# A change to a kernel

A Trainium2 kernel in raw Bass. Each change is traced through the code before it is run; then its result is given, and at the end why.

## The inputs

From the reference program:

~~~python
D_MODEL = 1024
BATCH = 1
SEQ = 256
DEPTH = 2
N_MIXERS = 2
N_A = (DEPTH + 1) // 2
N_B = DEPTH // 2
EPS = 1e-6
A_HEADS = 4
A_DQK = D_MODEL // 8
A_DV = D_MODEL // 4
A_CHUNK = 64
A_TOK = 2 * A_HEADS * A_DQK + 2 * A_HEADS * A_DV + 2 * A_HEADS
B_HEADS = 16
B_KV_HEADS = 2
B_GROUP = B_HEADS // B_KV_HEADS
B_HD = D_MODEL // 16
B_WINDOW = 128
B_BLOCK = 128
B_TOK = (B_HEADS + 2 * B_KV_HEADS) * B_HD
ROT_DIM = B_HD // 4
ROPE_THETA = 500000.0
N_MEM = 256
M_HEADS = 4
M_HD = D_MODEL // 8
M_Q = M_HEADS * M_HD
A_IN = A_TOK + M_Q
B_IN = B_TOK + M_Q
A_OUT = A_HEADS * A_DV + M_Q
B_OUT = B_HEADS * B_HD + M_Q
D_FF = 256 * ((8 * D_MODEL // 3 + 255) // 256)
DEPTH_2 = 1
CHUNK = 64
SSD_EXPAND = 2
SSD_INNER = SSD_EXPAND * D_MODEL
SSD_HEAD_DIM = 64
SSD_HEADS = SSD_INNER // SSD_HEAD_DIM
SSD_GROUPS = 4
SSD_HPG = SSD_HEADS // SSD_GROUPS
SSD_STATE = 128
SSD_CONV = 4
SSD_XBC = SSD_INNER + 2 * SSD_GROUPS * SSD_STATE
SCONV_DIM = D_MODEL
SCONV_K = 3
def setup_inputs(seed=0):
    out = dict(first_inputs(seed))
    for name, value in second_inputs(seed + 1).items():
        if name != "x":
            out[name + "_2"] = value
    return out
def setup_inputs(seed=0):
    import zlib
    import numpy as np
    out = dict(_drawn_inputs(seed))
    spreads = {}
    factors = {'mem_norm_g': 8.0,
     'ffn2_norm_g': 2.892,
     'xa_q_norm_g': 8.0,
     'xa_k_norm_g': 8.0,
     'a_h_norm_g': 3.782,
     'b_q_norm_g': 8.0,
     'b_k_norm_g': 8.0,
     'b_sinks': 200.0,
     'ssd_conv_b_2': 30.692,
     'norm_mix_w_2': 3.495,
     'd_skip_2': 57.0,
     'ssd_norm_w_2': 41.845,
     'norm_ffn_w_2': 5.353}
    for name, (base, spread) in spreads.items():
        noise = np.random.default_rng([zlib.crc32(name.encode()), seed]).standard_normal(out[name].shape)
        drawn = base * np.exp(spread * noise) if base else spread * noise
        out[name] = __import__('jax').numpy.asarray(drawn.astype(out[name].dtype))
    for name, factor in factors.items():
        out[name] = (out[name] * factor).astype(out[name].dtype)
    return out
~~~

## The kernel

This version passes the check below. Parts that the changes do not touch are left out, as marked.

~~~python
from contextlib import ExitStack
import concourse.bass as bass
import numpy as np
from concourse import mybir
F32 = mybir.dt.float32
F32R = mybir.dt.float32r
I32 = mybir.dt.int32
ALU = mybir.AluOpType
ACT = mybir.ActivationFunctionType
AXX = mybir.AxisListType.X
P = 128
T = 256
# ... lines 13 to 34 left out
    def at(self, step):
        return self.known[step] if self.known else 1
# ... lines 37 to 58 left out
    add("aproj", "d" * 8)
    add("sconv", "ggg" * 4)
    add("sproj", "dddd")
    add("w_o", "dddd")
    add("ffn4", ffn)
    return first, opens
def build(nc, a, out, known=None):
    U, OPENS = plan_units()
    NU = len(OPENS)
    fills = [sum(OPENS[v] for v in range(u + 1) if v % RING == u % RING) for u in range(NU)]
    counts = {e: Count((known or {}).get(e)) for e in ("vec", "act", "pe", "pool", "root")}
    vec, act_, pe_, pool_, root_ = (counts[e] for e in ("vec", "act", "pe", "pool", "root"))
    with ExitStack() as ctx:
        def sb(name, shape, dt=F32):
            return ctx.enter_context(nc.sbuf_tensor(name, shape, dt))
        def sem(name):
            return ctx.enter_context(nc.semaphore(name))
        w_raw = sb("w_raw", [P, RING, UNIT])
        w_hi = sb("w_hi", [P, RING, UNIT], F32R)
        w_lo = sb("w_lo", [P, RING, UNIT], F32R)
        x = sb("x", [P, 2, D])
        xg_hi = sb("xg_hi", [P, DT, T], F32R)
        xg_lo = sb("xg_lo", [P, DT, T], F32R)
        y_hi = sb("y_hi", [P, 16, T], F32R)
        y_lo = sb("y_lo", [P, 16, T], F32R)
        rstd = sb("rstd", [P, T])
        r2 = sb("r2", [P, T])
        norms = sb("norms", [P, 12])
        ssq, rn_v, rn_y, rn_t, rcol = norms[:, 0:4], norms[:, 4:6], norms[:, 6:8], norms[:, 8:10], norms[:, 10:12]
        ident = sb("ident", [P, P])
# ... lines 89 to 99 stand in the diff
        sinks = sb("sinks", [P, 16])
        inv_freq = sb("inv_freq", [P, 1])
        gain_qk = sb("gain_qk", [P, 2])
        gain_b = sb("gain_b", [P, 2])
        rope = band[:, 384:896].rearrange("p (k t) -> p k t", t=T)
        small = sb("small", [P, 64])
        mem_k = sb("mem_k", [P, 4, T])
        mem_v = sb("mem_v", [P, 2, 512])
        scr = sb("scr", [P, 14336])
        ps = ctx.enter_context(nc.psum_tensor("ps", [P, 8, 512], F32))
        STAT = 7
        def KB(at, size):
            return scr[:, int(at * 256):int((at + size) * 256)]
        def tiles(ap, n=T):
            return ap.rearrange("p (k t) -> p k t", t=n)
        rows, early = tiles(KB(12, 1.5), P), KB(13.5, 0.5)[0:24]
        pos = KB(39, 1).bitcast(I32)
        sq_out = tiles(KB(0, 8), D)
        gate_s, h_s = tiles(KB(8, 2)), tiles(KB(10, 2))
        memin = tiles(KB(24, 8), D)
        fin_gain, x_gain, yout = KB(12, 4), tiles(KB(16, 8), D), tiles(KB(24, 8), D)
        w_landed = [sem(f"w_landed{s}") for s in range(RING)]
        w_rounded = sem("w_rounded")
        w_split = sem("w_split")
        w_used = sem("w_used")
        drained = [sem(f"drained{b}") for b in range(RING)]
        loaded = sem("loaded")
        gain_loaded = sem("gain_loaded")
        x_loaded, mem_loaded = sem("x_loaded"), [sem(f"mem_loaded{q}") for q in range(4)]
        piece_landed = {(u, j): sem(f"piece_landed{u}{j}") for u, n in ((0, 4), (1, 2)) for j in range(n)}
        stored = sem("stored")
        rows_stored = sem("rows_stored")
# ... lines 132 to 140 left out
        vec_done, act_done, pe_done, pool_done = (sem(n) for n in ("vec_done", "act_done", "pe_done", "pool_done"))
# ... lines 142 to 190 left out
        def col(name, k=0):
            tile, at = GAIN[name]
            return cols[:, tile, at + k:at + k + 1]
# ... lines 194 to 217 left out
            return (xg_hi, xg_lo) if n else (y_hi, y_lo)
        nth = {int(p[0][3:]): k for k, p in enumerate(q for q in PHASES if q[0].startswith("ffn"))}
        a_q, a_k = tiles(KB(0, 4)), tiles(KB(4, 4))
        a_vt, a_v = tiles(KB(8, 8)), tiles(KB(16, 8), D)
        a_e, a_s = tiles(KB(24, 6), 384), tiles(KB(30, 6), 384)
        a_o = tiles(KB(36, 8))
        a_rows = tiles(KB(48, 8))
        GI, GF, GL, LOGF, CUM, GU, GM, GE = range(8)
        a_rden = tiles(KB(0, 4))
        a_h = tiles(KB(8, 8))
        a_hsq = tiles(KB(16, 8))
        u_col = small[:, 0:8]
        xq_a, xsq_a, p_a, pt_a = tiles(KB(44, 4)), tiles(KB(4, 4)), tiles(KB(16, 8)), tiles(KB(0, 8))
        m_stat, m_sum, m_inv, m_r, m_v, m_t = (small[:, 8 * k:8 * k + 8] for k in range(1, 7))
        b_x = tiles(KB(0, 10))
        b_kx = KB(10, 1)
        b_v = tiles(KB(11, 1), P)
        b_sqk, b_rv, b_ry, b_rt = (KB(at, 1) for at in (12, 13, 14, 15))
        b_sq = tiles(KB(36, 8), 512)
        b_sq_tiles = tiles(KB(36, 8))
        b_rows = KB(20, 1)[0:16]
        b_rot = tiles(KB(16, 4), 512)
        b_s = tiles(KB(24, 12), 384)
        b_pt = tiles(KB(36, 6), 384)
        B_STEPS = [(8, 1)] + [(2 * j, 2) for j in range(4)]
        xq_b, xsq_b, p_b, pt_b = tiles(KB(24, 4)), tiles(KB(28, 4)), tiles(KB(44, 8)), tiles(KB(28, 8))
        b_stat = sb("b_stat", [P, 5, 16, 2])
        b_r = sb("b_r", [P, 2, 16])
        b_rvt = small[:, 0:64]
# ... lines 247 to 257 stand in the diff
        s_zsq = tiles(KB(40, 4))
        g_v, g_y, g_t = KB(48, 2), KB(50, 2), KB(52, 2)
        s_gate = {("ga", tt): KB(16 + 4 * tt, 4) for tt in range(2)}
        s_gate.update({("gb", tt): g.rearrange("p a b -> p (a b)") for tt, g in enumerate((s_in, s_cv))})
        s_br = tiles(KB(32, 4), 512)
        s_merged = tiles(KB(36, 8), D)
        r_half = sb("r_half", [P, 2])
        def gate_bank(g, tt):
            return (4 + (U["ga"] + tt) % RING) if g == 0 else (2, 4 + (U["ga"] + 2) % RING)[tt]
        A_BANK, B_BANK = ((0, 3), (1, 2)), ((4, 5), (6, 7))
        ssd_small = sb("ssd_small", [P, 274])
        dt_bias, a_log = ssd_small[0:32, 0:1], ssd_small[0:32, 1:2]
        d_col, d_all = ssd_small[:, 2:18], ssd_small[:, 18:50]
        dt_col = ssd_small[:, 50:114]
        bias_col = ssd_small[:, 114:210]
        rise_col = ssd_small[:, 210:274].rearrange("p (b h) -> p h b", b=2)
        uses = [(kind, 4 * b + h) for kind, b in (("S", 0), ("S", 1), ("T", 0), ("T", 1), ("S", 2), ("S", 3), ("T", 2), ("T", 3))
                for h in range(4)]
        BANK = {use: 4 + (U["mixb"] + 4 + k) % RING for k, use in enumerate(uses)}
        BEFORE = {use: uses[k - 3] for k, use in enumerate(uses) if k > 2}
        def rot_bank(j):
            return ps[:, 2 + j % 2, :] if j else ps[:, STAT, :]
# ... lines 280 to 291 stand in the diff
        STEP_AT = {c: j for j, c in enumerate((9, 11, 12, 13, 15, 16, 17, 18))}
        GATED_AT = {12: (0,), 14: (1,), 15: (2,), 17: (3,), 20: (4, 5), 21: (6, 7)}
        SQUARED_AT = {13: (0,), 15: (1,), 16: (2,), 18: (3,), 21: (4, 5), 22: (6, 7)}
        def conv_tile(c):
            return 16 + 2 * c if c < 4 else 2 * (c - 4)
        def bank(u):
            return 4 + u % RING
        def wide(ap, n=2):
            return ap.unsqueeze(1).broadcast_to([ap.shape[0], n, ap.shape[1]])
        A_rows = nc.dram_tensor("ssd_decay_rows", (32, T), F32).ap()
        block = ctx.enter_context(nc.Block())
        @block.sync
        def _(sp):
            def load(u, src, i=0, split_cols=False):
                if isinstance(i, int) and u + 6 * i >= NU:
                    return
                if u >= RING:
                    sp.wait_ge(w_split, u - RING + 1 + 6 * i)
                raw = w_raw[:, u % RING, :]
                width = UNIT // len(src)
                for j, part in enumerate(src):
                    if split_cols:
                        dst = raw.rearrange("p (k c) -> p k c", k=4)[:, :, 256 * j:256 * j + 256]
                    else:
                        dst = raw[:, width * j:width * j + width].rearrange("p (k c) -> p k c", k=part.shape[1])
                    sp.dma_start(dst, part).then_inc(piece_landed[u, j] if u < 2 else w_landed[u % RING], 16)
            def ffn(f):
                u = U[f"ffn{f}"]
                def gate_up(v, i, n=0):
                    for half in range(2):
# ... lines 322 to 328 left out
                if f == 4:
                    sp.dma_start(fin_gain, a["final_norm_w_2"].partition_broadcast(P)).then_inc(fin_loaded, 16)
                with sp.Fori(0, (NI - 3) // 2) as n:
# ... lines 332 to 336 left out
            def small_inputs():
                sp.wait_ge(pool_done, pool_.at("rows 0"))
                for at, ap, n, tile in vec_rows[2:]:
                    w = ap.shape[1]
                    for c in range(0, P, w):
                        sp.dma_start(rows[at:at + n, tile, c:c + w], ap).then_inc(loaded, 16)
                for j in range(2):
                    sp.dma_start(gate_bias[:, j:j + 1], a["a_gate_b"][0][4 * j:4 * j + 4].unsqueeze(1)).then_inc(loaded, 16)
                for dst, src in ((dt_bias, a["dt_bias_2"]), (a_log, a["a_log_2"])):
                    sp.dma_start(dst, src[0].unsqueeze(1)).then_inc(loaded, 16)
                for dst, src in ((sinks[:, :], a["b_sinks"]), (d_all, a["d_skip_2"]), (pos, a["positions"])):
                    sp.dma_start(dst, src[0].partition_broadcast(P)).then_inc(loaded, 16)
                sp.dma_start(inv_freq[:, :], a["inv_freq"]).then_inc(loaded, 16)
            def mem():
                load(U["mem"], g_pieces(a["mem_w_kv"], 0))
                for j in (1, 2):
                    load(U["mem"] + j, g_src(a["mem_w_kv"], 256 * j))
                sp.dma_start(x[:, :, :], a["x"][0].rearrange("(k p) d -> p k d", p=P)).then_inc(x_loaded, 16)
                load(U["mem"] + 3, g_src(a["mem_w_kv"], 768))
            def mixa():
                for j, c in enumerate([A_GATES] + [256 * k for k in range(12)][:4] + [D + 256 * k for k in range(4)]
                                      + [A_TOK, A_TOK + 256] + [2 * D + 256 * k for k in range(4)]):
                    load(U["mixa"] + j, g_src(a["a_w_in"][0], c))
                for j in range(6):
                    load(U["mixa_out"] + j, d_src(a["a_w_out"][0], 256 * j))
            def mixb():
                for j, c in enumerate([B_TOK, B_TOK + 256, D] + [256 * k for k in range(4)]):
                    load(U["mixb"] + j, g_src(a["b_w_in"][0], c))
                for j, k in enumerate((4, 5, 0, 1, 2, 3)):
                    load(U["mixb_out"] + j, d_src(a["b_w_out"][0], 256 * k))
            def ssd():
                w = a["w_in_2"][0]
                load(U["dt"], g_src(w, SSD_DT))
                def decay_rows(j):
                    if j == 0:
                        sp.wait_ge(rows_stored, 16)
                    if j > 1:
                        sp.wait_ge(act_done, act_.at(f"S e {4 * j - 5} 1"))
                    sp.dma_start(a_slot(4 * j, 4), A_rows[4 * j:4 * j + 4, :].partition_broadcast(P)).then_inc(rows_landed[j % 2], 16)
                xbc = [SSD_XBC + 2048 + 256 * j for j in range(4)] + [SSD_XBC + 256 * j for j in range(4)]
                xz = [c + 256 * j for j in range(4) for c in (SSD_XBC + 1024, 0)]
                z = [1024 + 256 * j for j in range(4)]
                for c, at in enumerate(xbc + xz + z):
                    load(U["bc"] + c, g_src(w, at))
                    if c == 6:
                        sp.wait_ge(vec_done, vec.at("S A 1"))
                        sp.dma_start(A_rows, s_A).then_inc(rows_stored, 16)
                    if c in A_LOAD_AT:
                        decay_rows(A_LOAD_AT[c])
                for name, c in (("ga", SSD_GA), ("gb", SSD_GB)):
                    for j in range(4):
                        load(U[name] + j, row_src(w, 512 * (j % 2), c + 512 * (j // 2)))
                        if name == "ga" and 20 + j in A_LOAD_AT:
                            decay_rows(A_LOAD_AT[20 + j])
                for j in range(8):
                    load(U["aproj"] + j, row_src(a["w_ssd_proj_2"][0], 512 * (j % 4), 512 * (j // 4)))
                for j in range(4):
                    for k, c in enumerate((SSD_SC, SSD_SX, SSD_SB)):
                        load(U["sconv"] + 3 * j + k, g_src(w, c + 256 * j))
                for j in range(4):
                    load(U["sproj"] + j, row_src(a["w_sconv_proj_2"][0], 512 * (j % 2), 512 * (j // 2)))
                for j in range(4):
                    load(U["w_o"] + j, d_src(a["w_o_2"][0], 256 * j))
            for name, _, _ in PHASES:
                if name.startswith("ffn"):
                    ffn(int(name[3:]))
                elif name != "final":
                    {"mem": mem, "mixa": mixa, "mixb": mixb, "ssd": ssd}[name]()
            def store(tt, h):
                f = slice(512 * h, 512 * h + 512)
                sp.dma_start(out[0][tt * P:tt * P + P, f], yout[:, tt, f]).then_inc(stored, 16)
            sp.wait_ge(vec_done, vec.at("out 0 1"))
            store(0, 1)
            sp.wait_ge(act_done, act_.at("out 0 0"))
            store(0, 0)
            sp.wait_ge(vec_done, vec.at("out 1 1"))
            store(1, 1)
            sp.wait_ge(stored, 64)
        @block.gpsimd
        def _(pool):
            pool.memset(rows[:, :, :], 0.0).then_inc(pool_done, pool_("rows 0"))
            pool.memset(ones[:, :], 1.0).then_inc(pool_done, pool_("ones"))
            pool.memset(ident[:, :], 0.0).then_inc(pool_done, pool_("ident 0"))
            pool.wait_ge(pool_done, pool_.at("ident 0"))
            pool.affine_select(out=ident[:, :], in_=ident[:, :], compare_op=ALU.not_equal, fill=1.0, base=0,
                               pattern=[[-1, P]], channel_multiplier=1).then_inc(pool_done, pool_("ident"))
            def fill(dst, name, steps):
                pool.memset(dst, 0.0).then_inc(pool_done, pool_(name + " 0"))
# ... lines 425 to 434 left out
            fill(rotate[:, :], "rotate", [s for j in (0, B_HD) for s in (
                (rotate[:, j:j + 8], -1.0, -j - 8, [[-1, 8]], ALU.not_equal),
                (rotate[:, j + 8:j + 16], 1.0, -j, [[-1, 8]], ALU.not_equal))])
            fill(swap[:, :], "swap", [(swap[:, 0:64], 1.0, -64, [[-1, 64]], ALU.not_equal),
                                      (swap[:, 64:P], 1.0, 0, [[-1, 64]], ALU.not_equal)])
# ... lines 440 to 458 left out
            def weigh(j):
                for h in range(4 * j, 4 * j + 4):
                    pool.wait_ge(act_done, act_.at(f"S e {h} 2"))
                    pool.wait_ge(vec_done, vec.at(f"S CB {h // 8}"))
                    pool.tensor_tensor(e_slot(h), e_slot(h), s_cb[:, h // 8:h // 8 + 1], ALU.mult).then_inc(pool_done, pool_(f"S s {h}"))
            def ssd():
# ... lines 465 to 472 left out
                for c in range(24):
                    if c - 1 in STEP_AT:
                        weigh(STEP_AT[c - 1])
# ... lines 476 to 481 left out
        def _(act):
# ... lines 483 to 759 left out
            def ssd(n, gain):
# ... lines 761 to 781 left out
                def conv_silu(c):
# ... lines 783 to 785 left out
                    act.activation(s_x[:, t0:t0 + 2], s_cv[:, q:q + 2], ACT.Silu).then_inc(act_done, act_(f"S x {c}"))
# ... lines 787 to 790 left out
                def exps(j):
                    use("exp")
                    for h in range(4 * j, 4 * j + 4):
                        if h % 2 == 0:
                            act.wait_ge(vec_done, vec.at(f"S seg {h}"))
                            for i in (h, h + 1):
                                act.activation(e_slot(i)[:, 0, P:2 * P], a_slot(i)[:, 0, P:], ACT.Exp,
                                               bias=bias_col[:, 64 + i:65 + i]).then_inc(act_done, act_(f"S e {i} 1"))
                        for b in range(2):
                            e = e_slot(h)[:, 0, 2 * b * P:2 * b * P + P]
                            act.activation(e, e, ACT.Exp, bias=bias_col[:, 32 * b + h:32 * b + h + 1]).then_inc(act_done, act_(f"S e {h} {2 * b}"))
                for c in range(28):
# ... lines 803 to 805 left out
                    if c - 1 in STEP_AT and first:
                        exps(STEP_AT[c - 1])
# ... lines 808 to 813 left out
                    if c - 1 in STEP_AT and not first:
                        exps(STEP_AT[c - 1])
# ... lines 816 to 870 left out
            def z_square(i):
                act.wait_ge(vec_done, vec.at(f"S yz {i}"))
                act.activation(s_z[i], s_x[:, 2 * i:2 * i + 2], ACT.Square).then_inc(act_done, act_(f"S zsq {i}"))
            def high_tiles(ks):
                for k in ks:
                    act.wait_ge(vec_done, vec.at(f"S yn {k}"))
                    act.activation(y_hi[:, k], s_x[:, k], ACT.Copy).then_inc(act_done, act_(f"S hi {k}"))
# ... lines 878 to 917 left out
        def _(dve):
# ... lines 919 to 992 left out
            def evac(dst, u, i=0, scale=1.0, r=None):
                dve.wait_ge(w_used, u + 1 + 6 * i)
                dve.scalar_tensor_tensor(out=dst, in0=tiles(ps[:, bank(u), :]), scalar=scale, in1=wide(rstd[:, :] if r is None else r),
                                         op0=ALU.mult, op1=ALU.mult).then_inc(drained[u % RING], 1)
            def ffn(f, n, gain, factor):
# ... lines 998 to 1030 left out
                if f == 0:
                    next(extra)
                    dve.wait_ge(pe_done, pe_.at("vectors"))
                    dve.tensor_copy(cols[:, 0, N_EARLY:], ps[:, STAT, N_EARLY:P]).then_inc(vec_done, vec("cols 0"))
                    dve.tensor_copy(cols[:, 1:, :], ps[:, STAT, P:3 * P].rearrange("p (a b) -> p a b", a=2)).then_inc(vec_done, vec("cols"))
                    dve.wait_ge(vec_done, vec.at("cols"))
# ... lines 1037 to 1251 left out
                        dve.tensor_tensor(b_s[:, h % 8], ps[:, BANK["S", h], 0:384], window[:, :], ALU.add).then_inc(vec_done, vec(f"B s {h}"))
# ... lines 1253 to 1333 left out
            def ssd(n, gain, factor):
# ... lines 1335 to 1342 left out
                dve.wait_ge(vec_done, vec.at("S dt x"))
                dve.scalar_tensor_tensor(out=s_dtl, in0=s_dtx, scalar=-1.0, in1=s_dtx, op0=ALU.mult, op1=ALU.min).then_inc(vec_done, vec("S -abs"))
                for e in range(2):
                    dve.tensor_copy(d_col[64 * e:64 * e + 64], d_all[64 * e:64 * e + 64].rearrange("p (j e) -> p e j", e=2)[:, e]).then_inc(vec_done, vec(f"S d {e}"))
                dve.tensor_scalar(r_half[:, :], rcol, 0.5, None, ALU.mult).then_inc(vec_done, vec("S r half"))
                def dt_rows():
                    dve.wait_ge(act_done, act_.at("S softplus"))
                    dve.scalar_tensor_tensor(out=s_dt, in0=s_dtx, scalar=0.0, in1=s_dtl, op0=ALU.max, op1=ALU.add).then_inc(vec_done, vec("S dt"))
                    dve.wait_ge(vec_done, vec.at("S dt"))
                    dve.tensor_scalar(s_dA, s_dt, a_log, -1.0, ALU.mult, ALU.mult).then_inc(vec_done, vec("S dA"))
                    dve.wait_ge(vec_done, vec.at("S dA"))
                    for b in range(2):
                        blk = slice(b * P, b * P + P)
                        dve.tensor_tensor_scan(s_A[:, blk], ones[0:32, 0:1].broadcast_to([32, P]), s_dA[:, blk], 0.0, ALU.mult,
                                               ALU.add).then_inc(vec_done, vec(f"S A {b}"))
                    dve.wait_ge(vec_done, vec.at("S A 1"))
                    dve.tensor_scalar(s_nA, s_A, -1.0, None, ALU.mult).then_inc(vec_done, vec("S -A"))
                    dve.wait_ge(vec_done, vec.at("S -A"))
                    dve.tensor_scalar(s_cross[:, 0:P], s_nA[:, 0:P], s_A[:, P - 1:P], None, ALU.add).then_inc(vec_done, vec("S cross"))
                def taps(c, at):
                    q, k0 = 2 * (c % 2), U["bc"] + at
                    for tap_ in (2, 1, 0):
                        s = 3 - tap_
                        for t in range(2):
                            if tap_ == 2:
                                dve.wait_ge(act_done, act_.at(f"S tap {c} {t}"))
                                dve.wait_ge(drained[k0 % RING], fills[k0])
                            else:
                                dve.wait_ge(vec_done, vec.at(f"S tap{tap_ + 1} {c} {t}"))
                            dve.scalar_tensor_tensor(out=s_cv[:, q + t, s:], in0=s_in[:, q + t, 0:T - s], scalar=col(f"conv_w{tap_}", conv_tile(c) + t),
# ... lines 1373 to 1391 stand in the diff
                def skip(j):
                    for t in range(2):
                        k = 2 * j + t
                        dve.wait_ge(pe_done, pe_.at(f"S y {4 * j + 3}"))
                        dve.scalar_tensor_tensor(out=s_x[:, k], in0=s_x[:, k], scalar=d_col[:, k:k + 1], in1=ps[:, 2 + j % 2, t * T:t * T + T],
                                                 op0=ALU.mult, op1=ALU.add).then_inc(vec_done, vec(f"S y {k}"))
                def gate_z(i):
                    dve.wait_ge(act_done, act_.at(f"S z {i}"))
                    dve.wait_ge(vec_done, vec.at(f"S y {2 * i + 1}"))
                    dve.tensor_tensor(s_x[:, 2 * i:2 * i + 2], s_x[:, 2 * i:2 * i + 2], s_z[i], ALU.mult).then_inc(vec_done, vec(f"S yz {i}"))
                def group_root(i):
                    dve.wait_ge(pe_done, pe_.at(f"S zsum {4 * i + 3}"))
                    root(g_y, ps[:, STAT if i == 0 else 1, :], g_v, g_y, g_t, 1.0 / 512)
                def normed(ks):
                    for k in ks:
                        dve.scalar_tensor_tensor(out=s_x[:, k], in0=s_x[:, k], scalar=col("ssd_norm", k), in1=tiles(g_y)[:, k // 4 % 2],
                                                 op0=ALU.mult, op1=ALU.mult).then_inc(vec_done, vec(f"S yn {k}"))
                def lows(ks):
                    for k in ks:
                        dve.wait_ge(act_done, act_.at(f"S hi {k}"))
                        dve.tensor_tensor(y_lo[:, k], s_x[:, k], y_hi[:, k].bitcast(F32), ALU.subtract).then_inc(vec_done, vec(f"S lo {k}"))
                for c in range(28):
                    if c:
                        split(U["bc"] + c + 2)
                    if c == 1:
                        dt_rows()
                    if c == 4:
                        dve.wait_ge(pe_done, pe_.at("S cols"))
                        dve.tensor_copy(dt_col, ps[:, STAT, 0:64]).then_inc(vec_done, vec("S dt_col"))
                        dve.tensor_copy(ssd_small[:, 114:274], ps[:, STAT, 64:224]).then_inc(vec_done, vec("S bias_col"))
                    if c in (7, 8):
# ... lines 1423 to 1432 stand in the diff
                        gate_z(i)
                    if c in (21, 24):
                        group_root((c - 21) // 3)
                    if c == 22:
                        normed(range(0, 8))
                    if c == 23:
                        lows(range(0, 8))
                    if c == 24:
                        normed(range(8, 12))
                    if c == 25:
# ... lines 1443 to 1450 stand in the diff
                    elif c in Z_AT:
                        i = Z_AT[c]
                        if i > 5:
                            dve.wait_ge(act_done, act_.at(f"S x {i + 4}"))
                        evac(s_z[i], U["bc"] + c)
                for j in range(8):
                    k = U["aproj"] + j
                    split(k + 2)
                    if j % 4 == 3:
                        g = j // 4
                        for tt in range(2):
                            dve.wait_ge(w_used, k + 1)
                            dve.wait_ge(act_done, act_.at(f"S ga {g} {tt}"))
                            dve.scalar_tensor_tensor(out=s_merged[:, tt, 512 * g:512 * g + 512], in0=s_gate["ga", tt][:, 512 * g:512 * g + 512], scalar=1.0,
                                                     in1=ps[:, A_BANK[g][tt], :], op0=ALU.add, op1=ALU.mult).then_inc(vec_done, vec(f"S am {g} {tt}"))
                u = U["sconv"]
                dve.tensor_tensor(r2[:, :], rstd[:, :], rstd[:, :], ALU.mult).then_inc(vec_done, vec("S r2"))
                dve.wait_ge(vec_done, vec.at("S r2"))
                def conv_gated(j):
                    k, q = u + 3 * j, j % 2
                    dve.wait_ge(drained[(k + 2) % RING], fills[k + 2])
                    dve.wait_ge(vec_done, vec.at(f"S stap0 {j} 1"))
                    dve.tensor_tensor(sc_b[:, q], sc_b[:, q], sc_v[:, q], ALU.mult).then_inc(vec_done, vec(f"S sy {j}"))
                for j in range(4):
                    k, q = u + 3 * j, j % 2
                    split(k + 2)
                    if j:
                        conv_gated(j - 1)
                    evac(tiles(sc_c[:, q]), k, r=r2[:, :])
# ... lines 1480 to 1533 left out
            dve.memset(block_ones[:, :], 0.0).then_inc(vec_done, vec("block_ones 0"))
            dve.memset(head_rows[:, :, :], 0.0).then_inc(vec_done, vec("head_rows 0"))
            dve.wait_ge(vec_done, vec.at("head_rows 0"))
            for j in range(2):
                dve.memset(block_ones[64 * j:64 * j + 64, 64 * j:64 * j + 64], 1.0).then_inc(vec_done, vec(f"block_ones {j + 1}"))
# ... lines 1539 to 1545 left out
            dve.tensor_copy(cols[:, 0, 0:N_EARLY], ps[:, STAT, 0:N_EARLY]).then_inc(vec_done, vec("mem gain"))
# ... lines 1547 to 1613 left out
        def _(pe):
            def block_passes(dst, wsl, w_at, xh, xl, start, stop, inc=None):
                s = wsl
                hi, lo = w_hi[:, s, w_at:w_at + P], w_lo[:, s, w_at:w_at + P]
                pe.matmul(dst, hi, xh, start=start, stop=False, skip_group_check=True)
                pe.matmul(dst, hi, xl, start=False, stop=False, skip_group_check=True)
                last = pe.matmul(dst, lo, xh, start=False, stop=stop, skip_group_check=True)
                return last
            def row_passes(dst, xh, xl, s, at, start, stop, width=512):
                hi, lo = w_hi[:, s, at:at + width], w_lo[:, s, at:at + width]
                pe.matmul(dst, xh, hi, start=start, stop=False, skip_group_check=True)
                pe.matmul(dst, xh, lo, start=False, stop=False, skip_group_check=True)
                return pe.matmul(dst, xl, hi, start=False, stop=stop, skip_group_check=True)
# ... lines 1627 to 1661 left out
            def mem_turn_in(q):
                pe.wait_ge(mem_loaded[q], 16)
                for k in (2 * q, 2 * q + 1):
                    for tt in range(2):
                        last = pe.transpose(block_of(0, k)[:, tt * P:tt * P + P], memin[:, tt, k * P:k * P + P], ident[:, :])
# ... lines 1667 to 1693 left out
            def d_unit(u, it=0, Y=None, y0=0, start=False, norm=None, hidden=None):
# ... lines 1695 to 1697 left out
                for j, (tt, h) in enumerate(quarters(norm or 0)):
                    tok = slice(tt * P, tt * P + P)
                    if j == 3 and norm == len(PHASES) - 1:
                        pe.wait_ge(vec_done, vec.at("F partial"))
                        for c, dst in ((0, quarter(tt, h)[:, 0:256]), (256, ps[:, STAT, 0:256])):
                            for k in range(2):
                                last = row_passes(dst, yh[:, y0 + k, tok], yl[:, y0 + k, tok], s, k * D + 512 * h + c,
# ... lines 1705 to 1718 left out
            def turn(n, j):
# ... lines 1720 to 1722 left out
                for k in range(4 * h, 4 * h + 4):
                    last = pe.transpose(block_of(n, k)[:, tt * P:tt * P + P], x[:, tt, k * P:k * P + P], ident[:, :])
                if tt:
                    last.then_inc(turned, 1)
            def token_row(n):
                pe.wait_ge(rs_vec, root_.at(f"norm {n}") + 3)
                for tt in range(2):
                    last = pe.matmul(ps[:, STAT, tt * P:tt * P + P], rcol[:, tt:tt + 1].broadcast_to([P, P]), ident[:, :], start=True, stop=True)
                last.then_inc(stat_done, 1)
            def ffn(f, n):
# ... lines 1733 to 1737 left out
                if f == 0:
                    mem_values(u - 2)
                    pe.wait_ge(loaded, 16 * N_SMALL)
                    for tile in range(3):
                        last = pe.transpose(ps[:, STAT, tile * P:tile * P + P], rows[:, tile, :], ident[:, :])
                    last.then_inc(pe_done, pe_("vectors"))
                gate_up(u + 1, 1, norm=n)
                def hidden(i):
                    pe.wait_ge(ffn_h, 2 * (NI * nth[f] + i) + 2)
                    for fb in range(2):
                        for tt in range(2):
                            last = pe.transpose(ps[:, 6, fb * T + tt * P:fb * T + tt * P + P], h_s[:, tt, fb * P:fb * P + P], ident[:, :])
# ... lines 1750 to 1784 left out
            def mem_values(u):
                for mt in range(2):
                    for k in range(4):
                        evacuated(u + k // 2)
                        last = pe.transpose(ps[:, 2 + mt, k * P:k * P + P], tiles(KB(32, 4))[:, k, mt * P:mt * P + P], ident[:, :])
# ... lines 1790 to 1792 left out
            def selector(h, rows_=4):
                return ident[0:rows_, h:h + 1].broadcast_to([rows_, P])
# ... lines 1795 to 1806 left out
            def mem_turn(tag, p, base, free):
                free()
                for h in range(4):
                    for tt in range(2):
                        pe.wait_ge(vec_done, vec.at(f"{tag} m p {2 * h + tt}"))
                        for mt in range(2):
                            last = pe.transpose(half(base + h, mt)[:, tt * P:tt * P + P], p[:, 2 * h + tt, mt * P:mt * P + P], ident[:, :])
# ... lines 1814 to 1821 left out
            def mixa(n):
# ... lines 1823 to 1831 left out
                for tt in range(2):
                    last = pe.transpose(ps[:, STAT, 4 * tt:4 * tt + 4], g[:, GU, tt * P:tt * P + P], ident[0:4, 0:4])
# ... lines 1834 to 1846 left out
                for h in range(4):
                    pe.wait_ge(vec_done, vec.at(f"A s {h}"))
                    pe.matmul(ps[0:4, STAT, 0:T], head_rows[:, h, :], a_s[:, h, 0:T], start=h == 0, stop=False, skip_group_check=True)
                    last = pe.matmul(ps[0:4, STAT, P:T], head_rows[:, h, :], a_s[:, h, T:], start=False, stop=h == 3, skip_group_check=True)
# ... lines 1851 to 1853 left out
                for j in range(2):
# ... lines 1855 to 1860 left out
                    if j == 0:
                        evacuated(u + 8)
                        for b in range(4):
                            for k in range(4):
                                last = pe.transpose(ps[:, b, k * P:k * P + P], a_vt[:, 4 * (b % 2) + k, (b // 2) * P:(b // 2) * P + P], ident[:, :])
                        last.then_inc(pe_done, pe_("A v"))
                for h in range(4):
                    pe.wait_ge(act_done, act_.at("A v 3"))
                    for e in range(2):
                        c = h * T + e * P
                        pe.matmul(half(h, e), a_v[:, 0, c:c + P], a_s[:, h, 0:T], start=e == 0, stop=False, skip_group_check=True)
                        last = pe.matmul(half(h, e)[:, P:], a_v[:, 1, c:c + P], a_s[:, h, T:], start=False, stop=e == 1, skip_group_check=True)
# ... lines 1873 to 1900 left out
            def mixb(n):
                u, v = U["mixb"], U["mixb_out"]
                def pair(j):
# ... lines 1904 to 1910 left out
                    pe.matmul(rot_bank(j)[:, 0:w * T], rotate[:, :], b_x[:, t0:t0 + w].rearrange("p a b -> p (a b)"), start=True,
# ... lines 1912 to 1934 left out
                def turn_probs(b):
                    for h in range(4 * b, 4 * b + 4):
                        bank_free("T", h)
                        pe.wait_ge(vec_done, vec.at(f"B p {h} 1"))
                        for o in (0, P, 2 * P):
                            last = pe.transpose(ps[:, BANK["T", h], o:o + P], b_s[:, h % 8, o:o + P], ident[:, :])
                        last.then_inc(pe_done, pe_(f"B pT {h}"))
                def values(b):
                    if b:
                        pe.wait_ge(vec_done, vec.at(f"B lo {b - 1}"))
                    for h in range(4 * b, 4 * b + 4):
# ... lines 1946 to 1951 left out
                        pe.matmul(o[:, P:], b_v[:, 0, vh], pt[:, P:2 * P], start=True, stop=False, skip_group_check=True)
                        last = pe.matmul(o[:, P:], b_v[:, 1, vh], pt[:, 2 * P:], start=False, stop=True, skip_group_check=True)
# ... lines 1954 to 1968 left out
                pe.matmul(ps[:, STAT, T:], block_ones[:, :], b_sqk, start=True, stop=True).then_inc(pe_done, pe_("B sum"))
# ... lines 1970 to 1976 left out
                for kt in range(2):
                    pe.transpose(ps[:, STAT, kt * P:kt * P + P], b_x[:, 9, kt * P:kt * P + P], ident[:, :])
                pe.matmul(ps[:, STAT, T:], swap[:, :], b_x[:, 8], start=True, stop=True).then_inc(pe_done, pe_("B k v"))
# ... lines 1980 to 1989 left out
                for tt in range(2):
                    last = pe.transpose(ps[:, STAT, T + 16 * tt:T + 16 * tt + 16], b_rows[:, tt * P:tt * P + P], ident[0:16, 0:16])
                last.then_inc(pe_done, pe_("B qcol"))
                pe.wait_ge(vec_done, vec.at("B sin 4"))
                out_unit(0)
                scores(1)
                turn_probs(0)
                values(0)
                out_unit(1)
                turn_probs(1)
                values(1)
                scores(2)
                scores(3)
                out_unit(2)
                out_unit(3)
                for b in (2, 3):
                    turn_probs(b)
                    values(b)
                    out_unit(b + 2)
            def ssd(n):
                g_unit(U["dt"], offs=(0,), norm=n)
                def columns():
                    pe.wait_ge(vec_done, vec.at("S cross"))
                    for k, r in enumerate((s_dt[:, 0:P], s_dt[:, P:], s_nA[:, 0:P], s_nA[:, P:], s_cross[:, 0:P], s_A[:, 0:P], s_A[:, P:])):
                        last = pe.transpose(ps[:, STAT, 32 * k:32 * k + 32], r, ident[0:32, 0:32])
                    last.then_inc(pe_done, pe_("S cols"))
                def products(half_):
                    pe.wait_ge(act_done, act_.at(f"S x {2 + half_}"))
                    for g in (2 * half_, 2 * half_ + 1):
                        b, c = s_x[:, 16 + g], s_x[:, 20 + g]
                        pe.matmul(ps[:, g, 0:T], b[:, 0:P], c, start=True, stop=True)
# ... lines 2021 to 2030 stand in the diff
                        pe.wait_ge(vec_done, vec.at("S CB 3"))
                    else:
                        pe.wait_ge(vec_done, vec.at(f"S y {2 * j - 3}"))
                    pe.wait_ge(vec_done, vec.at(f"S xdt {j} 1"))
                    for h in range(4 * j, 4 * j + 4):
                        pe.wait_ge(pool_done, pool_.at(f"S s {h}"))
# ... lines 2037 to 2044 stand in the diff
                        pe.wait_ge(vec_done, vec.at("S xdt 7 1"))
                    if i == 4:
                        pe.wait_ge(vec_done, vec.at("S CB 1"))
                    pe.wait_ge(pool_done, pool_.at(f"S zsq {i}"))
                    pe.matmul(half(STAT if i < 4 else 1, i // 2), ones[:, :], s_zsq[:, i % 4], start=i % 2 == 0,
                              stop=i % 2 == 1, skip_group_check=True).then_inc(pe_done, pe_(f"S zsum {i}"))
                def gate_unit(name, j):
                    g = j // 2
                    if name == "gb":
                        pe.wait_ge(act_done, act_.at(f"S ga {g} 1"))
                    elif j == 0:
                        evacuated(U["ga"] - 3)
                        evacuated(U["ga"] - 2)
                    elif j == 2:
                        evacuated(U["ga"] - 1)
                        pe.wait_ge(vec_done, vec.at("S y 13"))
                    row_unit(U[name] + j, [gate_bank(g, tt) for tt in range(2)], (xg_hi, xg_lo), 4 * (j % 2), j % 2 == 0, j % 2 == 1)
                for c in range(28):
                    if c < 20:
                        g_unit(U["bc"] + c)
                    else:
                        gate_unit("ga" if c < 24 else "gb", c % 4)
                    if c == 0:
                        token_row(n)
                    if c == 3:
                        columns()
                    if c in (6, 7):
                        products(c - 6)
                    if c - 2 in STEP_AT:
                        scan(STEP_AT[c - 2])
                    if c in STEP_AT:
                        x_turned(STEP_AT[c])
                    for i in {20: range(4), 22: (4, 5), 23: (6, 7)}.get(c, ()):
                        z_sum(i)
                for j in range(8):
                    g = j // 4
                    if j == 0:
                        pe.wait_ge(vec_done, vec.at("S y 15"))
                        pe.wait_ge(vec_done, vec.at("S CB 0"))
# ... lines 2084 to 2089 left out
                def merged_turn(g):
                    pe.wait_ge(vec_done, vec.at(f"S merged {g} 1"))
                    for k in range(4):
                        for tt in range(2):
                            last = pe.transpose(ps[:, B_BANK[g][k // 2], (k % 2) * T + tt * P:(k % 2) * T + tt * P + P],
                                                s_merged[:, tt, 512 * g + P * k:512 * g + P * k + P], ident[:, :])
# ... lines 2096 to 2111 left out
            pe.wait_ge(pool_done, pool_.at("ident"))
            mem_turn_in(0)
            pe.wait_ge(gain_loaded, 32)
            pe.transpose(ps[:, STAT, 0:N_EARLY], early, ident[0:N_EARLY, 0:N_EARLY]).then_inc(pe_done, pe_("mem gain"))
# ... lines 2116 to 2140 left out
~~~

## The check

Each version is built for the chip and then run in the instruction-level simulator with its race detector on. The run must end, and the outputs must be finite and agree with the reference within bounds. A version can fail by a data race, a semaphore race, a deadlock, NaN or inf, wrong values, a read of memory that it has not written, or a refusal by the build. The simulator fills memory that was never written with NaN and refuses most reads of bytes that still belong to an earlier tile.

## Change 1, to the kernel above

~~~diff
--- before.py
+++ after.py
@@ -89,11 +89,9 @@
         ones = sb("ones", [P, P])
         cols = sb("cols", [P, 3, P])
         mask = sb("mask", [P, 384])
-        band = sb("band", [P, 896])
+        band = sb("band", [P, 1536])
         window = band[:, 0:384]
-        block_ones = sb("block_ones", [P, P])
-        rotate = sb("rotate", [P, P])
-        swap = sb("swap", [P, P])
+        block_ones, rotate, swap = (band[:, 896 + k * P:1024 + k * P] for k in range(3))
         pair_rows = sb("pair_rows", [P, 32])
         head_rows = sb("head_rows", [P, 4, 4])
         gate_bias = sb("gate_bias", [4, 2])
@@ -247,11 +245,11 @@
         BLOCKS = ((0, P), (P, 384))
         sc_c, sc_prod, sc_v, sc_b = (tiles(KB(at, 4), 512) for at in (8, 12, 16, 20))
         s_x = tiles(KB(0, 24))
-        s_xdt = tiles(KB(24, 6), 768)
+        s_xdt = tiles(KB(24, 4), 512)
         s_cb = tiles(KB(40, 6), 384)
         s_A = KB(46, 1)[0:32]
-        s_Ab = tiles(KB(30, 8))
-        s_e, s_e2 = tiles(KB(47, 9), 384), tiles(band[:, 0:768], 384)
+        s_Ab = tiles(KB(28, 8))
+        s_e, s_e2, s_e3 = tiles(KB(47, 9), 384), tiles(band[:, :], 384), tiles(KB(36, 3), 384)
         s_in, s_cv = mem_k, tiles(mem_v[:, :, :].rearrange("p a b -> p (a b)"))
         s_nA, s_dtx, s_dtl, s_dt, s_dA, s_cross = (KB(24 + k, 1)[0:32] for k in range(6))
         s_z = [s_x[:, 16 + 2 * i:18 + 2 * i] for i in range(4)] + [s_in[:, 0:2], s_in[:, 2:4], s_cv[:, 0:2], s_cv[:, 2:4]]
@@ -280,12 +278,14 @@
         def half(b, h):
             return ps[:, b, (h % 2) * T:(h % 2) * T + T]
         def e_slot(h, n=1):
-            i = h % 8
-            return s_e[:, i:i + n] if i < 6 else s_e2[:, i - 6:i - 6 + n]
+            i = h % 12
+            return s_e[:, i:i + n] if i < 6 else s_e2[:, i - 6:i - 6 + n] if i < 10 else s_e3[:, i - 10:i - 10 + n]
         def pair02(h):
             return e_slot(h, 2).rearrange("p h (b t) -> p h b t", b=3)[:, :, 0::2]
         def a_slot(h, n=1):
             return s_Ab[:, h % 8:h % 8 + n]
+        def x_bank(j):
+            return 0 if j % 2 else STAT
         A_LOAD_AT = {8: 0, 9: 1, 15: 2, 17: 3, 18: 4, 19: 5, 21: 6, 22: 7}
         CONV_AT = {c if c < 8 else 2 * c - 8: c for c in range(12)}
         Z_AT = {9 + 2 * i if i < 4 else 12 + i: i for i in range(8)}
@@ -1373,19 +1373,19 @@
                                                      in1=s_cv[:, q + t, s:], op0=ALU.mult, op1=ALU.add).then_inc(vec_done, vec(f"S tap{tap_} {c} {t}"))
                 def times_dt(j):
                     dve.wait_ge(pe_done, pe_.at(f"S xT {j}"))
-                    if j > 2:
-                        dve.wait_ge(pe_done, pe_.at(f"S y {4 * j - 9}"))
+                    if j > 1:
+                        dve.wait_ge(pe_done, pe_.at(f"S y {4 * j - 5}"))
                     for tt in range(2):
-                        dst = s_xdt[:, tt, 256 * (j % 3):256 * (j % 3) + 256].rearrange("p (h e) -> p h e", e=64)
+                        dst = s_xdt[:, tt, 256 * (j % 2):256 * (j % 2) + 256].rearrange("p (h e) -> p h e", e=64)
                         dtc = dt_col[:, 32 * tt + 4 * j:32 * tt + 4 * j + 4].unsqueeze(2).broadcast_to([P, 4, 64])
-                        dve.tensor_tensor(dst, ps[:, STAT, tt * T:tt * T + T].rearrange("p (h e) -> p h e", e=64), dtc,
+                        dve.tensor_tensor(dst, ps[:, x_bank(j), tt * T:tt * T + T].rearrange("p (h e) -> p h e", e=64), dtc,
                                           ALU.mult).then_inc(vec_done, vec(f"S xdt {j} {tt}"))
                 def segments(j):
                     for h in (4 * j, 4 * j + 2):
                         dve.wait_ge(rows_landed[j % 2], 16 * (j // 2) + 16)
                         dve.wait_ge(vec_done, vec.at("S bias_col"))
-                        if h > 7:
-                            dve.wait_ge(pe_done, pe_.at(f"S y {h - 7}"))
+                        if h > 11:
+                            dve.wait_ge(pe_done, pe_.at(f"S y {h - 11}"))
                         rise = rise_col[:, h:h + 2].unsqueeze(3).broadcast_to([P, 2, 2, P])
                         dve.tensor_tensor(pair02(h), a_slot(h, 2).rearrange("p h (b t) -> p h b t", b=2), rise,
                                           ALU.min).then_inc(vec_done, vec(f"S seg {h}"))
@@ -1423,10 +1423,12 @@
                         for g in (2 * c - 14, 2 * c - 13):
                             dve.wait_ge(pe_done, pe_.at(f"S CB {g}"))
                             dve.tensor_tensor(s_cb[:, g], ps[:, g, 0:384], mask[:, :], ALU.mult).then_inc(vec_done, vec(f"S CB {g}"))
+                    if c in STEP_AT:
+                        segments(STEP_AT[c])
+                    if c - 1 in STEP_AT:
+                        times_dt(STEP_AT[c - 1])
                     if c - 1 in CONV_AT:
                         taps(CONV_AT[c - 1], c - 1)
-                    if c - 1 in STEP_AT:
-                        times_dt(STEP_AT[c - 1])
                     if c - 3 in STEP_AT:
                         skip(STEP_AT[c - 3])
                     for i in GATED_AT.get(c, ()):
@@ -1443,8 +1445,6 @@
                         normed(range(12, 16))
                     if c > 25:
                         lows(range(4 * c - 96, 4 * c - 92))
-                    if c in STEP_AT:
-                        segments(STEP_AT[c])
                     if c in CONV_AT:
                         q = 2 * (CONV_AT[c] % 2)
                         evac(s_in[:, q:q + 2], U["bc"] + c)
@@ -2021,10 +2021,10 @@
                         pe.matmul(ps[:, g, T:384], b[:, P:], c[:, P:], start=True, stop=True).then_inc(pe_done, pe_(f"S CB {g}"))
                 def x_turned(j):
                     pe.wait_ge(act_done, act_.at(f"S x {j + 4}"))
-                    pe.wait_ge(vec_done, vec.at(f"S xdt {j - 1} 1" if j else "S bias_col"))
+                    pe.wait_ge(vec_done, vec.at(f"S xdt {j - 2} 1" if j > 1 else "S CB 0" if j else "S bias_col"))
                     for tt in range(2):
                         for t in range(2):
-                            last = pe.transpose(ps[:, STAT, tt * T + t * P:tt * T + t * P + P], s_x[:, 2 * j + t, tt * P:tt * P + P], ident[:, :])
+                            last = pe.transpose(ps[:, x_bank(j), tt * T + t * P:tt * T + t * P + P], s_x[:, 2 * j + t, tt * P:tt * P + P], ident[:, :])
                     last.then_inc(pe_done, pe_(f"S xT {j}"))
                 def scan(j):
                     if j < 2:
@@ -2037,8 +2037,8 @@
                         e, t = h % 2, h % 4 // 2
                         o = ps[64 * e:64 * e + 64, 2 + j % 2, t * T:t * T + T]
                         w = e_slot(h)[:, 0]
-                        pe.matmul(o, s_xdt[:, 0, 64 * (h % 12):64 * (h % 12) + 64], w[:, 0:T], start=True, stop=False, skip_group_check=True)
-                        pe.matmul(o[:, P:], s_xdt[:, 1, 64 * (h % 12):64 * (h % 12) + 64], w[:, T:], start=False, stop=True,
+                        pe.matmul(o, s_xdt[:, 0, 64 * (h % 8):64 * (h % 8) + 64], w[:, 0:T], start=True, stop=False, skip_group_check=True)
+                        pe.matmul(o[:, P:], s_xdt[:, 1, 64 * (h % 8):64 * (h % 8) + 64], w[:, T:], start=False, stop=True,
                                   skip_group_check=True).then_inc(pe_done, pe_(f"S y {h}"))
                 def z_sum(i):
                     if i == 0:
~~~

### Trace

1. Hunks in order.
 - `band` grows from 896 to 1536 columns. `block_ones`, `rotate` and `swap` become views at columns 896, 1024 and 1152.
 - `s_xdt` shrinks to KB 24–28, `s_Ab` moves from KB 30–38 to KB 28–36, `s_e2` covers all of `band`, and `s_e3` is new at KB 36–39.
 - `e_slot` has 12 slots. `x_bank(j)` is PSUM bank 0 for odd j and STAT (7) for even j.
 - `times_dt`: wait `S y 4j-5`, a ring of two blocks, reads from `x_bank`.
 - `segments`: wait `S y h-11`.
 - In the DVE loop, `segments` and `times_dt` move ahead of `taps`; the old places go.
 - `x_turned`: new wait and bank. `scan`: `h % 8` indexing.

2. Space. `bank(u)` is 4 + u % RING below STAT = 7, and `BEFORE` steps back 3, so RING is 3; a 4×512 unit gives UNIT 2048.
 - Weights: 9×8192 = 73728. x, xg, y: 8192+16384+32768 = 57344, running 131072. rstd and r2 2048, norms 48, ident and ones 1024, cols and mask 3072, band 6144: 143408.
 - pair_rows, head_rows, gate_bias 200; sinks to gain_b 84; small 256; mem_k and mem_v 8192; scr 57344: 209484. b_stat, b_r, r_half, ssd_small 1872: 211356.
 - The Trainium skill's SBUF page gives about 208 KiB usable, leaving about 1,400 bytes. Net growth is 1024. Allocations in left-out lines are not visible, but the printed tensors fit.

3. Do the three constants survive until their use? They occupy band 896–1280, apart from `window` (0–384) and `rope` (384–896). DVE fills `block_ones` and Pool fills the other two, under the same names. The printed readers are in `mixb` ("B sum", "B k v", `pair`). Slots 8 and 9 (band 768–1536) are first overwritten by `segments(2)` in `ssd`, on a DVE that has already waited on `S cols` from PE, whose matmuls complete in program order. Closed for the printed readers.

4. Do the slots wrap correctly? h = 0–5 lie in `s_e`, 6–9 in `s_e2`, 10–11 in `s_e3`. Pairs start at even h, so none straddles an edge. For h = 12 the old users of slots 0 and 1 are h = 0 and 1, and the wait is `S y 1`. For h = 30 slots 6 and 7 held h = 18 and 19, and the wait is `S y 19`. Both are the last reader, in PE order.

5. `s_xdt` ring: block j%2 was last read by `scan(j-2)`, heads 4j-8 to 4j-5; the wait is `S y 4j-5`. At j = 2 that is `S y 3`, at j = 7 `S y 23`. `scan` reads 64·(h%8), so h = 8 reads column 0 and block 0. Consistent.

6. Bank 0: who holds it before x_turned(1)? `products` puts CB group 0 there, and DVE reads it at c = 7. The wait at j = 1 is `S CB 0`, which closes it. Later turns wait for `S xdt j-2 1`. The next printed owner is `A_BANK[0]` in aproj, behind `S y 15`, which comes from `skip(7)` after `times_dt(7)` on DVE. `z_sum` into STAT waits for `S xdt 7 1`, later than the last STAT user (j = 6).

7. Deadlock by the new order? `segments(3)` at DVE c = 13 needs `S y 3`, scan(0) at PE c = 11. `times_dt(3)` at DVE c = 14 needs scan(1), PE c = 13, which needs `times_dt(1)` at DVE c = 12. The last, `times_dt(7)` at DVE c = 19, needs scan(5) at PE c = 18, which needs `times_dt(5)` at DVE c = 17. PE unit bc+18 needs its split at DVE c = 16. Each need points backwards, so no cycle shows.

8. What lived under the moved `s_Ab`? `KB(24 + k, 1)` for k = 0–5 places s_nA 24, s_dtx 25, s_dtl 26, s_dt 27, s_dA 28, s_cross 29. The old `s_Ab` began at KB 30, beyond all six. The new one begins at 28: a_slot(0) is KB 28 = `s_dA`, a_slot(1) is KB 29 = `s_cross`. decay_rows(0) writes a_slot(0, 4), KB 28–32, on all 128 partitions, so partitions 0–31 of both are overwritten.

9. Is `s_dA` finished? Its last printed readers are the scans; SP waits for `S A 1` at c = 6, before that DMA. Closed.

10. Is `s_cross` finished? DVE writes it in `dt_rows` at c = 1, after `S A 1`. PE reads it in `columns()`, called at PE c = 3 after `g_unit(U["bc"] + 3)`, transposing `s_cross[:, 0:P]` sixth of seven and signalling `S cols`.
 - The DMA goes out in the SP loop at c = 8. `rows_stored` ≥ 16 traces only to `S A 1`, earlier than both the write and the read.
 - load(bc+8) waits `w_split` ≥ bc+8-3+1 = bc+6, meaning unit bc+5 has been split. DVE calls `split(U["bc"] + c + 2)`, so bc+5 is split at DVE c = 3.

11. Does DVE c = 3 imply that PE has finished `columns()`? evac at DVE c = 2 waits `w_used` ≥ bc+3, so PE has finished unit bc+2 only. Slot (bc+5)%3 equals that of bc+2, so reuse of the weight slot also asks only for bc+2. The DVE wait on `S cols` stands at c = 4, after the split that releases SP. In `decay_rows`, j = 0 carries no other wait; the `act_done` wait is for j > 1. The bodies of `split` and the ACT rounding are left out, but no printed increment carries `S cols` to SP.

12. Concretely: PE may still be in unit bc+3, with the transposes behind it, when SP issues the load of bc+8 and then the broadcast into KB 28–32. The DVE write of `s_cross` is ordered through the later split, but PE's read against the DMA's write is not. The Trainium skill's overview says engines synchronise only through semaphores, so nothing holds the DMA back. If the row lands first, bias columns 64 onward are built from decay row 1 instead of the cross values.

13. `s_e3` at KB 36–39: its last use is h = 23, and `s_merged` (KB 36–44) follows the gating after `S y 15`. `s_xdt` over KB 24–28 is first written after `S xT 0`, behind `S bias_col` and so `S cols`. Both are clean.

14. Weighing: the counts, banks and ring waits hold. The one fault met is the unordered pair on KB 29, DMA write of a_slot(1) against PE read of `s_cross`. The forecast is a data race reported during `ssd`, ahead of any comparison of values; the residual doubt is an ordering in the unseen `split` or rounding lines.

Verdict before the run: it fails with a data race (chance of passing: 15 in 100).

### Result

The version failed with a data race.

~~~text
RaceCondition: Single-core race (core 0)
WRITE(scr) without proper synchronization with prior op READ(scr) which is PE instruction #5546, but this WRITE is only synchronized with PE instructions through #5493. The current op is SDMA packets on HWDGE queue of SP (qSPDynamicHW) engines 0,1,2,3,4,5,6,7,8,9,10,11,12,13,14,15 (#387 on engine 0).
Prior Instruction I-9426 :  PE Matmult out=[dt.float32@ps_set+3712:[[4096, 128], [1, 32]]] in=[dt.float32@ident_set:[[128, 32], [1, 32]], dt.float32@scr_set+7424:[[14336, 32], [1, 128]]] start_tensor_calc=True stop_tensor_calc=True is_transpose=True tile_size=(32, 128) tile_position=(0, 0) 
Current Instruction I-735 :  SP DMACopy wait:S[rows_stored]>=16 out=[dt.float32@scr_set+7168:[[14336, 128], [1, 1024]]] in=[dt.float32@ssd_decay_rows_set:[[0, 128], [1, 1024]]] queue=qSPDynamicHW mode=Copy oob_is_err=True cce_op=AluOpType.bypass single_packet=False ant_dge_precooked=True  update:S[rows_landed0]+=16
~~~

## Trying a fix

Steps 8 to 12 found this. `scr_set+7424` is KB 29, `s_cross`; `ps_set+3712` is STAT column 128, so k = 4 in `columns()`. The writing DMA starts at 7168, KB 28, `a_slot(0, 4)`, and waits only for `rows_stored`. The moved `s_Ab` needs `S cols` before `decay_rows(0)`.

~~~diff
--- before.py
+++ after.py
@@ -371,4 +371,5 @@
                     if j == 0:
                         sp.wait_ge(rows_stored, 16)
+                        sp.wait_ge(pe_done, pe_.at("S cols"))
                     if j > 1:
                         sp.wait_ge(act_done, act_.at(f"S e {4 * j - 5} 1"))
~~~

`S cols` is signalled by the last of seven transposes, and `columns()` itself waits for `S cross`, so the DMA now follows both the write and the read of KB 29. No deadlock shows: PE reaches `S cols` after unit bc+3, which SP loads well before it stops at c = 8. Space is unchanged. What remains is a hidden second fault, chiefly from the earlier `segments` in the DVE order or from a left-out user of bank 0 or the constants. Chance of passing: 85 in 100.

The patched version passed the check.

The run confirms that no further fault trips the check; the patched version was not run on a chip. The patch cures the fault and keeps the change whole. It gives up the overlap of the first row DMA with `columns()`. The cause's "waits only for `rows_stored`" holds for the DMA's own line: SP has by then also passed `S A 1` and the `w_split` waits, neither of which covers the read.

## Why change 1 failed

The case turns on the rule that a write needs an ordered path from every earlier read of its bytes. The Trainium skill's architecture page gives its ground: engines run in parallel and synchronise only through semaphores. Before the change the row DMA began at KB 30, so placement alone protected `s_cross`. A chip could be harmed too: if the rows land early, `bias_col` columns 64 to 95 take decay row 1. That outcome was not run.

The trace in hindsight. The forecast was right, and by the real cause: steps 8, 10, 11 and 12 find the overlap on KB 29 and the missing order.

Step 10 has a false count: "sixth of seven". In `columns()` the order is two of `s_dt`, two of `s_nA`, then `s_cross`, so it is fifth, k = 4. The argument does not depend on it.

Steps 11 and 14 kept a doubt about the left-out bodies of `split` and the rounding. The failing run settles it, as PE is synchronised only through #5493 against the read at #5546. Steps 2, 3 and 13 rested on printed allocations and readers only. The patched version supports, in the simulator, the closures on space, rings, bank 0 and deadlock.

To carry over. When a scratch buffer is moved over other live tiles, list every earlier reader and writer of the newly covered bytes, and trace the new writer's waits to the completion of each, or of a later instruction that cannot finish before it, as the last transpose in `columns()` does here. A wait reached through weight splitting may prove only that an earlier matmul unit has finished.
